# A change to a kernel

A Trainium2 kernel in raw Bass. Each change is traced through the code before it is run; then its result is given, and at the end why.

## The inputs

From the reference program:

~~~python
D_MODEL = 1024
BATCH = 1
SEQ = 1024
DEPTH = 1
GLA_HEADS = 4
GLA_DK = 64
GLA_DV = 128
GLA_RANK = 16
GLA_GATE_TEMP = 16.0
GLA_CHUNK = 64
GLA_WIDTH = GLA_HEADS * GLA_DV
DIFF_HEADS = 4
DIFF_DH = 64
DIFF_DV = 2 * DIFF_DH
DIFF_WIDTH = DIFF_HEADS * DIFF_DV
Q_BLOCK = 128
MIX_WIDTH = GLA_WIDTH + DIFF_WIDTH
REL_BUCKETS = 32
REL_MAX_DIST = 128
D_FF = 2816
CONV_WIDTH = 3
N_MOD = 6
EPS = 1e-6
IN_SIZES = (
    GLA_HEADS * GLA_DK,
    GLA_HEADS * GLA_DK,
    GLA_WIDTH,
    GLA_WIDTH,
    GLA_RANK,
    GLA_RANK,
    DIFF_HEADS * 2 * DIFF_DH,
    DIFF_HEADS * 2 * DIFF_DH,
    DIFF_WIDTH,
)
IN_TOTAL = sum(IN_SIZES)
_first_inputs = first_inputs
_narrow_inputs = first_inputs
DEPTH_2 = 2
GRID_W = 64
CTX_LEN = 256
MIX_WIDTH_2 = D_MODEL
S5_WIDTH = (3 * MIX_WIDTH_2) // 4
FNET_WIDTH = MIX_WIDTH_2 - S5_WIDTH
S5_H = 16
S5_GROUPS = S5_WIDTH // S5_H
S5_P = 64
FNET_GROUPS = 4
FNET_GW = FNET_WIDTH // FNET_GROUPS
POOL_WIDTH = MIX_WIDTH_2 // 2
CONV_K = 3
def setup_inputs(seed=0):
    out = dict(first_inputs(seed))
    for name, value in second_inputs(seed + 1).items():
        if name != "x":
            out[name + "_2"] = value
    return out
def setup_inputs(seed=0):
    import zlib
    import numpy as np
    out = dict(_drawn_inputs(seed))
    spreads = {}
    factors = {'diff_lambda_q1': 30.656,
     'diff_lambda_q2': 8.0,
     'ctx_2': 64.0,
     'c_ctx_2': 64.0,
     'norm_g_2': 8.0,
     'ada_b_2': 3.869,
     's5_lam_re_2': 64.0,
     's5_lam_im_2': 37.728,
     's5_log_step_2': 58.92,
     's5_b_re_2': 49.072,
     's5_b_im_2': 43.24,
     's5_c_re_2': 53.624,
     's5_c_im_2': 50.536,
     's5_d_2': 7.824,
     's5_glu_w_2': 2.905,
     's5_glu_b_2': 42.532,
     'pool_scale_2': 41.186,
     'final_g_2': 8.005}
    for name, (base, spread) in spreads.items():
        noise = np.random.default_rng([zlib.crc32(name.encode()), seed]).standard_normal(out[name].shape)
        drawn = base * np.exp(spread * noise) if base else spread * noise
        out[name] = __import__('jax').numpy.asarray(drawn.astype(out[name].dtype))
    for name, factor in factors.items():
        out[name] = (out[name] * factor).astype(out[name].dtype)
    return out
~~~

## The kernel

This version passes the check below. Parts that the changes do not touch are left out, as marked.

~~~python
import numpy as np
import concourse.bass as bass
from concourse import mybir
from contextlib import ExitStack
F32 = mybir.dt.float32
F32R = mybir.dt.float32r
ACT = mybir.ActivationFunctionType
ALU = mybir.AluOpType
P = 128
D = 1024
L = 1024
KD = D // P
# ... lines 13 to 82 left out
class Streams:
    def __init__(self, nc, ctx):
        self.staged = [ctx.enter_context(nc.sbuf_tensor(f"w_staged{s}", [P, D], F32)) for s in range(2)]
        self.hi = [ctx.enter_context(nc.sbuf_tensor(f"w_hi{s}", [P, D], F32R)) for s in range(2)]
        self.lo = [ctx.enter_context(nc.sbuf_tensor(f"w_lo{s}", [P, D], F32R)) for s in range(2)]
        self.loaded = [ctx.enter_context(nc.semaphore(f"w_loaded{s}")) for s in range(2)]
        self.hi_ready = ctx.enter_context(nc.semaphore("w_hi_ready"))
        self.split = ctx.enter_context(nc.semaphore("w_split"))
# ... lines 91 to 98 left out
def project(nc, st, name, weights, n, kb, rhs_hi, rhs_lo, tokens, evacuator, evacuate, store=None, before=(), beside=None, stats=None,
            after=None, ahead=(), tail=None, late=False, early=0, vector_low=False, warm=0, open_gate=None):
    base, loads, taken, ready = st.strips, tuple(st.loads), st.taken, st.ready
# ... lines 102 to 107 left out
    with ExitStack() as ctx:
# ... lines 109 to 115 left out
        def _(sp):
            def load(i):
                if i >= 2:
                    sp.wait_ge(st.split, base + i - 1)
                sp.dma_start(st.staged[i % 2][:, 0:widths[i]], units[i]).then_inc(st.loaded[i % 2], 16)
# ... lines 121 to 158 left out
        def _(act):
            def high(i):
# ... lines 161 to 163 left out
                nc.scalar.copy(st.hi[i % 2][:, 0:widths[i]], st.staged[i % 2][:, 0:widths[i]]).then_inc(st.hi_ready, 1)
# ... lines 165 to 199 left out
        def _(pool):
# ... lines 201 to 205 left out
            for i in () if vector_low else range(ready, len(units) - (late or stats is not None) if len(ahead) else n):
                pool.wait_ge(st.hi_ready, base + i + 1)
                nc.gpsimd.tensor_tensor(st.lo[i % 2][:, 0:widths[i]], st.staged[i % 2][:, 0:widths[i]],
                                        st.hi[i % 2][:, 0:widths[i]].bitcast(F32), ALU.subtract).then_inc(st.split, 1)
# ... lines 210 to 215 left out
        def _(dve):
            def low(i):
                dve.wait_ge(st.hi_ready, base + i + 1)
                nc.vector.tensor_tensor(st.lo[i % 2][:, 0:widths[i]], st.staged[i % 2][:, 0:widths[i]],
                                        st.hi[i % 2][:, 0:widths[i]].bitcast(F32), ALU.subtract).then_inc(st.split, 1)
# ... lines 221 to 287 left out
                    for k in range(kb):
                        products(i, k, pieces[1:])
                        if k == 0:
                            stats.early_sums(pe)
                        if k == 1:
                            stats.last_sums(pe, 0)
                        if k == 3:
                            stats.spread(pe, 0)
                    break
                if tail is not None and i == n - 1:
                    for piece in pieces:
                        for k in range(kb):
                            last = products(i, k, [piece])
                        if piece is pieces[0]:
                            last.then_inc(first_piece, 1)
                    last.then_inc(st.done, 1)
                    break
                for k in range(kb):
                    products(i, k)
    st.strips += n
    st.taken += n - (open_gate is not None)
    st.ready = len(ahead)
    st.late = late
    st.loads = [loads[0] + 16 * ((n + 1) // 2), loads[1] + 16 * (n // 2)]
def odd_mixer(nc, g, st, rhs_hi, rhs_lo, odd, proj, before, ahead, open_gate):
    S = 4
    PADDED = L + 16
    UNITS = ([("w_opc", s) for s in range(S)] + [u for j in range(S) for u in (("w_opc", S + j), ("w_ox", j))]
             + [("w_ob", j) for j in range(S)] + [("w_oz", k) for k in range(KD)])
    n = len(UNITS)
    units = [g.dram[w][j] for w, j in UNITS] + list(ahead)
    FIRST_Z = n - KD
    base, loads, taken = st.strips, tuple(st.loads), st.taken
    room = odd[:, 0:S, :].rearrange("p a t -> p (a t)")
    pad, win = room[:, 0:PADDED], [room[:, (1 + s) * PADDED:(2 + s) * PADDED] for s in range(2)]
    conv, inv = [odd[:, j, :] for j in range(S)], [odd[:, S + s, :] for s in range(S)]
    taps = lambda k, j: g.vecs[:, VEC["conv_w2"] + 4 * k + j:VEC["conv_w2"] + 4 * k + j + 1]
    with ExitStack() as ctx:
        pw = ctx.enter_context(nc.sbuf_tensor("pool_w", [P, S, P], F32))
        ps = [ctx.enter_context(nc.psum_tensor("ps_odd0", [P, L], F32)), open_gate.room]
        ps_pool = before.rms.last_ps
        loaded = ctx.enter_context(nc.semaphore("pool_loaded"))
        stepped = ctx.enter_context(nc.semaphore("pool_stepped"))
        pooled = ctx.enter_context(nc.semaphore("pooled"))
        multiplied = ctx.enter_context(nc.semaphore("pool_multiplied"))
        pool_taken = ctx.enter_context(nc.semaphore("pool_taken"))
        gated = ctx.enter_context(nc.semaphore("odd_gated"))
        block = ctx.enter_context(nc.Block())
        @block.sync
        def _(sp):
            sp.dma_start(pw[:, :, :], g.dram["pool_w"].rearrange("s p n -> p s n")).then_inc(loaded, 16)
            for s in range(S):
                sp.dma_start(inv[s], g.dram["pool_inv"][s:s + 1, :].to_broadcast([P, L])).then_inc(loaded, 16)
            for i in range(2, n + 2):
                sp.wait_ge(st.split, base + i - 1)
                sp.dma_start(st.staged[i % 2][:, :], units[i]).then_inc(st.loaded[i % 2], 16)
        @block.scalar
        def _(act):
            def silu(k):
                i = FIRST_Z + k
                act.wait_ge(st.done, base + i + 1)
                if k == 0:
                    act.wait_ge(st.evacuated, taken + FIRST_Z)
                nc.scalar.activation(odd[:, k, :], ps[i % 2][:, :], ACT.Silu).then_inc(gated, 1)
            def take_pool(s):
                act.wait_ge(multiplied, s + 1)
                at = VEC["pool_scale"] + s
                nc.scalar.mul(proj[:, s, :], ps_pool[:, :], g.vecs[:, at:at + 1]).then_inc(pool_taken, 1)
            def high(i):
                act.wait_ge(st.loaded[i % 2], loads[i % 2] + 16 * (i // 2) + 16)
                act.wait_ge(st.done, base + i - 1)
                nc.scalar.copy(st.hi[i % 2][:, :], st.staged[i % 2][:, :]).then_inc(st.hi_ready, 1)
            before.scalar(act)
            for i in range(2, n):
                high(i)
                if 7 <= i < 7 + S:
                    take_pool(i - 7)
                if i - 2 >= FIRST_Z:
                    silu(i - 2 - FIRST_Z)
            silu(KD - 2)
# ... lines 368 to 374 stand in the diff
        @block.tensor
        def _(pe):
            def products(i, k):
                for part, (w, r) in enumerate(((st.hi, rhs_hi), (st.hi, rhs_lo), (st.lo, rhs_hi))):
                    for a in range(0, L, BANK):
                        last = nc.tensor.matmul(ps[i % 2][:, a:a + BANK], w[i % 2][:, k * P:(k + 1) * P], r[:, k, a:a + BANK],
                                                start=(k == 0 and part == 0), stop=(k == KD - 1 and part == 2))
                if k == KD - 1:
                    last.then_inc(st.done, 1)
            def pool_product(s):
                pe.wait_ge(pooled, s + 1)
                if s == 0:
                    pe.wait_ge(loaded, 16 * (S + 1))
                else:
                    pe.wait_ge(pool_taken, s)
                for a in range(0, L, BANK):
                    last = nc.tensor.matmul(ps_pool[:, a:a + BANK], pw[:, s, :], proj[:, s, a:a + BANK], start=True, stop=True)
                last.then_inc(multiplied, 1)
            before.products(pe, ps, 0, 1)
            for i in range(2, n):
                pe.wait_ge(st.split, base + i + 1)
                if i < FIRST_Z + 2:
                    pe.wait_ge(st.evacuated, taken + i - 1)
                else:
                    pe.wait_ge(gated, i - 1 - FIRST_Z)
                for k in range(KD):
                    products(i, k)
                if 5 <= i < 5 + S:
                    pool_product(i - 5)
        @block.vector
        def _(dve):
            count = 0
            def then(instruction):
                nonlocal count
                count += 1
                instruction.then_inc(stepped, 1)
                dve.wait_ge(stepped, count)
            def take_out(i):
                w, j = UNITS[i]
                here = ps[i % 2][:, :]
                dve.wait_ge(st.done, base + i + 1)
                if w == "w_opc":
                    nc.vector.tensor_copy(proj[:, j, :], here).then_inc(st.evacuated, 1)
                elif w == "w_ox":
                    dve.wait_ge(st.evacuated, taken + i)
                    nc.vector.tensor_tensor(proj[:, S + j, :], here, proj[:, S + j, :], ALU.mult).then_inc(st.evacuated, 1)
                else:
                    to = proj[:, S + j, :] if S + j < KD - 1 else odd[:, KD - 1, :]
                    nc.vector.tensor_tensor(to, here, conv[j], ALU.mult).then_inc(st.evacuated, 1)
            def windows(s):
                w = POOL_WINDOWS[s]
                dve.wait_ge(st.evacuated, taken + s + 1)
                then(nc.vector.tensor_copy(pad[:, 8:8 + L], proj[:, s, :]))
                have, m, width, slot = pad, 1, PADDED, 0
                while m < w:
                    then(nc.vector.tensor_tensor(win[slot][:, 0:width - m], have[:, 0:width - m], have[:, m:width], ALU.add))
                    have, width, m, slot = win[slot], width - m, 2 * m, 1 - slot
                first = 8 - w // 2
                mean = win[slot][:, 0:L]
                then(nc.vector.tensor_tensor(mean, have[:, first:first + L], inv[s], ALU.mult))
                nc.vector.tensor_tensor(proj[:, s, :], mean, proj[:, s, :], ALU.subtract).then_inc(pooled, 1)
                dve.wait_ge(pooled, s + 1)
            def convolve(j):
                cx, c = proj[:, S + j, :], conv[j]
                dve.wait_ge(st.evacuated, taken + S + 2 * j + 2)
                then(nc.vector.tensor_scalar(c, cx, taps(1, j), None, ALU.mult))
                then(nc.vector.scalar_tensor_tensor(c[:, 1:L], cx[:, 0:L - 1], taps(0, j), c[:, 1:L], ALU.mult, ALU.add))
# ... lines 442 to 447 stand in the diff
            for i in range(1, FIRST_Z):
                if i > 1:
                    take_out(i)
                if 1 <= i <= S:
                    windows(i - 1)
                if S + 1 <= i < 3 * S and (i - S) % 2:
                    convolve((i - S) // 2)
            for k in range(KD - 1):
                dve.wait_ge(gated, k + 1)
                if k < S:
                    dve.wait_ge(pool_taken, k + 1)
                nc.vector.tensor_tensor(odd[:, k, :], odd[:, k, :], proj[:, k, :], ALU.mult)
    st.strips += n
    st.ready = len(ahead)
    st.late = True
    st.taken += FIRST_Z
    st.loads = [loads[0] + 16 * (n // 2), loads[1] + 16 * (n // 2)]
class Store:
    def __init__(self, nc, ctx, name, tokens, to, back=None, left_open=None):
        self.places = [ctx.enter_context(nc.sbuf_tensor(f"{name}_place{s}", [P, tokens], F32)) for s in range(2)]
        self.stored = [(left_open or ctx).enter_context(nc.semaphore(f"{name}_stored{s}")) for s in range(2)]
        self.to, self.back, self.left_open = to, back, left_open is not None
class Norms:
    def __init__(self, nc, ctx):
        self.gained = ctx.enter_context(nc.semaphore("norm_gained"))
        self.squared = ctx.enter_context(nc.semaphore("norm_squared"))
        self.added = ctx.enter_context(nc.semaphore("norm_added"))
        self.summed = ctx.enter_context(nc.semaphore("norm_summed"))
        self.rooted = ctx.enter_context(nc.semaphore("norm_rooted"))
        self.inverted = ctx.enter_context(nc.semaphore("norm_inverted"))
        self.spread = ctx.enter_context(nc.semaphore("norm_spread"))
        self.placed = ctx.enter_context(nc.semaphore("norm_placed"))
        self.scaled = ctx.enter_context(nc.semaphore("norm_scaled"))
        self.hi_ready = ctx.enter_context(nc.semaphore("norm_hi_ready"))
        self.split = ctx.enter_context(nc.semaphore("norm_split"))
        self.half_out = ctx.enter_context(nc.semaphore("norm_half_out"))
        self.half_squared = ctx.enter_context(nc.semaphore("norm_half_squared"))
        self.half_scaled = ctx.enter_context(nc.semaphore("norm_half_scaled"))
        self.half_high = ctx.enter_context(nc.semaphore("norm_half_high"))
        self.half_split = ctx.enter_context(nc.semaphore("norm_half_split"))
        self.h_out = ctx.enter_context(nc.semaphore("half_norm_out"))
        self.h_squared = ctx.enter_context(nc.semaphore("half_norm_squared"))
        self.h_summed = ctx.enter_context(nc.semaphore("half_norm_summed"))
        self.h_meant = ctx.enter_context(nc.semaphore("half_norm_meant"))
        self.h_rooted = ctx.enter_context(nc.semaphore("half_norm_rooted"))
        self.h_inverted = ctx.enter_context(nc.semaphore("half_norm_inverted"))
        self.h_spread = ctx.enter_context(nc.semaphore("half_norm_spread"))
        self.n_halved = 0
        self.n_half_out = 0
        self.n_half_split = 0
        self.n_half_scaled = 0
        self.n_added = 0
        self.n_strips = 0
        self.n_norms = 0
        self.n_gains = 0
        self.n_placed = 0
        self.n_scaled = 0
        self.n_split = 0
def strip(x, k):
    return x[:, bass.ds(k, 1), :].rearrange("p a t -> p (a t)")
class Part:
    split0 = None
    halved = False
    def sync(self, sp):
        pass
    def scalar(self, act):
        pass
    def vector(self, dve):
        pass
    def gpsimd(self, pool):
        pass
    def tensor(self, pe):
        pass
    def reached(self, pe, k):
        pass
class InverseRms(Part):
    def __init__(self, nc, g, nm, ctx, name, x, kb, tokens, rstd=None, psum=None, squares=None, acc=None, cols=None, halved=False):
        self.nc, self.g, self.nm, self.x, self.kb = nc, g, nm, x, kb
        self.tiles = tokens // P
        self.sq = squares
# ... lines 528 to 692 left out
class SplitHalves(Part):
    def __init__(self, nc, g, nm, st, ctx, name, x, weight, scale, shift, hi, lo, rms, t):
        self.nc, self.g, self.nm, self.st, self.x, self.t, self.rms = nc, g, nm, st, x, t, rms
        self.gain = ctx.enter_context(nc.sbuf_tensor(f"gain_{name}", [P, whole_lines(KD)], F32))[:, 0:KD]
        self.weight, self.scale, self.shift, self.hi, self.lo = weight, scale, shift, hi, lo
# ... lines 698 to 713 left out
    def low_strip(self, dve, q):
        h, k = divmod(q, KD)
        at = self.rms.HALVES[h]
        dve.wait_ge(self.nm.hi_ready, self.split0 + q + 1)
        self.nc.vector.scalar_tensor_tensor(self.lo[:, k, at], self.place(q), self.shift[:, k:k + 1], self.hi[:, k, at].bitcast(F32),
                                            ALU.add, ALU.subtract).then_inc(self.nm.split, 1)
    def high_strip(self, act, q):
        h, k = divmod(q, KD)
        act.wait_ge(self.nm.scaled, self.scaled0 + q + 1)
        self.nc.scalar.activation(self.hi[:, k, self.rms.HALVES[h]], self.place(q), ACT.Identity, bias=self.shift[:, k:k + 1]).then_inc(self.nm.hi_ready, 1)
    def vector(self, dve):
        nc, nm, st = self.nc, self.nm, self.st
# ... lines 726 to 731 left out
        for q in range(1, 2 * KD):
            self.scale_strip(dve, q)
            if q == 1:
                dve.wait_ge(st.hi_ready, self.strips + 2)
                nc.vector.tensor_tensor(st.lo[1][:, :], st.staged[1][:, :], st.hi[1][:, :].bitcast(F32), ALU.subtract).then_inc(st.split, 1)
# ... lines 737 to 743 left out
    def scalar(self, act):
        st = self.st
        act.wait_ge(st.loaded[1], self.loaded + 16)
        act.wait_ge(st.done, self.strips)
        self.nc.scalar.copy(st.hi[1][:, :], st.staged[1][:, :]).then_inc(st.hi_ready, 1)
# ... lines 749 to 757 left out
        st, nc = self.st, self.nc
# ... lines 759 to 779 left out
class ScaleSplit(Part):
    def __init__(self, nc, g, nm, ctx, name, x, kb, weight, scale, shift, hi, lo, rstd, t, halved=False):
        self.nc, self.g, self.nm, self.x, self.kb, self.t, self.rstd = nc, g, nm, x, kb, t, rstd
        self.gain = ctx.enter_context(nc.sbuf_tensor(f"gain_{name}", [P, whole_lines(kb)], F32))[:, 0:kb]
        self.weight, self.scale, self.shift, self.hi, self.lo = weight, scale, shift, hi, lo
# ... lines 785 to 795 left out
    def apply(self, dve):
        nc, nm, t = self.nc, self.nm, self.t
        for k in range(self.kb + 1):
            if k == 0 and self.halved:
# ... lines 800 to 802 left out
                for a, ready, at, done in ((0, nm.half_high, self.half0 + 1, nm.half_split), (BANK, nm.hi_ready, self.split0 + 1, nm.split)):
                    dve.wait_ge(ready, at)
                    nc.vector.scalar_tensor_tensor(self.lo[:, 0, a:a + BANK], t[0][:, a:a + BANK], self.shift[:, 0:1],
                                                   self.hi[:, 0, a:a + BANK].bitcast(F32), ALU.add, ALU.subtract).then_inc(done, 1)
# ... lines 807 to 812 left out
            if k > self.halved:
                dve.wait_ge(nm.hi_ready, self.split0 + k)
                nc.vector.scalar_tensor_tensor(self.lo[:, k - 1, :], t[(k - 1) % 2], self.shift[:, k - 1:k], self.hi[:, k - 1, :].bitcast(F32),
                                               ALU.add, ALU.subtract).then_inc(nm.split, 1)
# ... lines 817 to 819 left out
    def scalar(self, act):
        if self.halved:
            for a, ready, at, done in ((0, self.nm.half_scaled, self.half_scaled0 + 1, self.nm.half_high),
                                       (BANK, self.nm.scaled, self.scaled0 + 1, self.nm.hi_ready)):
                act.wait_ge(ready, at)
                self.nc.scalar.activation(self.hi[:, 0, a:a + BANK], self.t[0][:, a:a + BANK], ACT.Identity, bias=self.shift[:, 0:1]).then_inc(done, 1)
        for k in range(self.halved, self.kb):
            act.wait_ge(self.nm.scaled, self.scaled0 + k + 1)
            self.nc.scalar.activation(self.hi[:, k, :], self.t[k % 2], ACT.Identity, bias=self.shift[:, k:k + 1]).then_inc(self.nm.hi_ready, 1)
# ... lines 829 to 846 left out
    def __init__(self, nc, g, nm, ctx, name, x, kb, weight, scale, shift, hi, lo, rms, t, summed=False, inverted=False, also=None):
        self.nm, self.rms, self.summed, self.inverted, self.also = nm, rms, summed, inverted, also
        self.split = ScaleSplit(nc, g, nm, ctx, name, x, kb, weight, scale, shift, hi, lo, rms.rstd, t, rms.halved)
# ... lines 850 to 875 left out
class SplitParts(Part):
    def __init__(self, nc, nm, x, kb, hi, lo, halved=False, open_gate=None):
        self.open_gate = open_gate
        self.nc, self.nm, self.x, self.kb, self.hi, self.lo = nc, nm, x, kb, hi, lo
# ... lines 880 to 882 left out
    def scalar(self, act, behind_first=None):
        if self.halved:
            for a, done in ((0, self.nm.half_high), (BANK, self.nm.hi_ready)):
                self.nc.scalar.copy(self.hi[:, 0, a:a + BANK], self.x[:, 0, a:a + BANK]).then_inc(done, 1)
        for k in range(self.halved, self.kb):
            if self.open_gate is not None and k == self.open_gate.k:
                act.wait_ge(self.open_gate.multiplied, 1)
            self.nc.scalar.copy(self.hi[:, k, :], self.x[:, k, :]).then_inc(self.nm.hi_ready, 1)
# ... lines 891 to 894 left out
    def vector(self, dve, behind_first=None):
        if self.halved:
            for a, ready, at, done in ((0, self.nm.half_high, self.half0 + 1, self.nm.half_split),
                                       (BANK, self.nm.hi_ready, self.split0 + 1, self.nm.split)):
                dve.wait_ge(ready, at)
                self.nc.vector.tensor_tensor(self.lo[:, 0, a:a + BANK], self.x[:, 0, a:a + BANK], self.hi[:, 0, a:a + BANK].bitcast(F32),
                                             ALU.subtract).then_inc(done, 1)
        for k in range(self.halved, self.kb):
            dve.wait_ge(self.nm.hi_ready, self.split0 + k + 1)
            self.nc.vector.tensor_tensor(self.lo[:, k, :], self.x[:, k, :], self.hi[:, k, :].bitcast(F32),
                                         ALU.subtract).then_inc(self.nm.split, 1)
# ... lines 906 to 911 left out
        self.nc, self.st, self.k, self.ps, self.function, self.bias, self.out, self.other = nc, st, k, ps, function, bias, out, other
# ... lines 913 to 967 left out
class S5Parameters:
# ... lines 969 to 1001 left out
        for to, name in ((self.b_in, "s5_b"), (self.par[:, 2 * GROUPS * SH:4 * GROUPS * SH], "s5_c")):
# ... lines 1003 to 1030 left out
    def exponential(self, dve, x, to):
# ... lines 1032 to 1034 left out
        self.then(dve, v.tensor_scalar(t0, t0, self.ROUND, None, ALU.subtract))
# ... lines 1036 to 1049 left out
    def angles(self, dve):
# ... lines 1051 to 1053 left out
        self.then(dve, v.tensor_scalar(turns, turns, self.ROUND, None, ALU.subtract))
# ... lines 1055 to 1066 left out
    def raise_powers(self, dve):
# ... lines 1068 to 1070 left out
        for doubling, m in enumerate((1, 2, 4)):
# ... lines 1072 to 1078 left out
            self.then(dve, v.tensor_tensor(high[:, :, 0, :], a, b, ALU.subtract))
# ... lines 1080 to 1083 left out
    def factors(self, dve):
# ... lines 1085 to 1097 left out
        self.then(dve, v.tensor_tensor(f_im, f_im, t1, ALU.subtract))
# ... lines 1099 to 1123 left out
    def place_inputs(self, pool, half):
# ... lines 1125 to 1131 left out
        to, x, y, op = (("bb_re", b_re, b_im, ALU.subtract), ("bb_im", b_im, b_re, ALU.add))[half]
# ... lines 1133 to 1138 left out
def front(nc, g, st, nm, lam, x_in, mixed, cond):
    PIECES = 4
    HALF = KD // 2 * BANK
    with ExitStack() as ctx:
# ... lines 1143 to 1165 left out
        def _(sp):
# ... lines 1167 to 1176 left out
            for i in range(2):
                sp.dma_start(st.staged[i][:, :], g.dram["w_in"][FIRST_STRIPS[i]]).then_inc(st.loaded[i], 16)
        @block.scalar
        def _(act):
# ... lines 1181 to 1198 left out
            for i in range(2):
                act.wait_ge(st.loaded[i], 16)
                nc.scalar.copy(st.hi[i][:, :], st.staged[i][:, :]).then_inc(st.hi_ready, 1)
# ... lines 1202 to 1231 left out
        def _(dve):
# ... lines 1233 to 1243 left out
            for i in range(2):
                dve.wait_ge(st.hi_ready, i + 1)
                nc.vector.tensor_tensor(st.lo[i][:, :], st.staged[i][:, :], st.hi[i][:, :].bitcast(F32),
                                        ALU.subtract).then_inc(st.split, 1)
            dve.wait_ge(row_turned, PIECES)
            nc.vector.tensor_tensor(g.mod[:, 0:4 * PIECES, 0], mod[:, :, 0], g.vecs[:, VEC["b_ada"]:VEC["b_ada"] + 4 * PIECES], ALU.add)
def projections(nc, g, st, x_in, qk, fwd, mixed, kst_tok, decay, norm, hi, lo, cond, image_stored):
# ... lines 1251 to 1262 left out
    base, loads = st.strips, tuple(st.loads)
# ... lines 1264 to 1271 left out
    with ExitStack() as ctx:
# ... lines 1273 to 1304 left out
        def _(sp):
# ... lines 1306 to 1309 left out
            for i, (name, j) in enumerate(UNITS):
                if i >= READY:
                    sp.wait_ge(st.split, base + i - 1)
                    sp.dma_start(st.staged[i % 2][:, :], g.dram[name][j]).then_inc(st.loaded[i % 2], 16)
# ... lines 1314 to 1333 left out
        def _(act):
# ... lines 1335 to 1358 left out
            for i in range(READY, n):
                act.wait_ge(st.loaded[i % 2], loads[i % 2] + 16 * (i // 2) + 16)
                act.wait_ge(st.done, base + i - 1)
                nc.scalar.copy(st.hi[i % 2][:, :], st.staged[i % 2][:, :]).then_inc(st.hi_ready, 1)
# ... lines 1363 to 1370 left out
        def _(pool):
            for i in range(READY, n):
                pool.wait_ge(st.hi_ready, base + i + 1)
                nc.gpsimd.tensor_tensor(st.lo[i % 2][:, :], st.staged[i % 2][:, :], st.hi[i % 2][:, :].bitcast(F32),
                                        ALU.subtract).then_inc(st.split, 1)
# ... lines 1376 to 1448 left out
        def _(dve):
# ... lines 1450 to 1474 left out
            def first_half(r, s, d):
# ... lines 1476 to 1480 left out
                nc.vector.tensor_tensor(z, z, nab, ALU.subtract).then_inc(chained, 1)
# ... lines 1482 to 1490 left out
                nc.vector.tensor_tensor(by_chunk(kst), ends(d).unsqueeze(2).to_broadcast([P, NCHUNK, CHUNK]), by_chunk(cs),
                                        ALU.subtract).then_inc(chained, 1)
# ... lines 1493 to 1533 left out
    st.ready = 0
    st.loads = [loads[0] + 16 * ((n + 1) // 2), loads[1] + 16 * (n // 2)]
# ... lines 1536 to 1771 left out
def diff_lambda(nc, g, lam, ctx):
# ... lines 1773 to 1783 left out
    def vector(dve):
# ... lines 1785 to 1791 left out
        nc.vector.tensor_tensor(lam, dots[:, 0:1], dots[:, 1:2], ALU.subtract).then_inc(by_dve, 1)
# ... lines 1793 to 1795 left out
class Positions(Part):
# ... lines 1797 to 1803 left out
    def vector(self, dve):
# ... lines 1805 to 1809 left out
        v.tensor_tensor(high, part[:, 1:L], part[:, 0:L - 1], ALU.subtract).then_inc(by_dve, 1)
# ... lines 1811 to 1813 left out
        v.tensor_tensor(low, part[:, 1:L], part[:, 0:L - 1], ALU.subtract).then_inc(by_dve, 1)
# ... lines 1815 to 1822 left out
def general_bias(nc, g, image_stored):
# ... lines 1824 to 1826 left out
    with ExitStack() as ctx:
# ... lines 1828 to 1854 left out
        def _(dve):
            v = nc.vector
            uneven = dve.value_load(g.uneven[0:1, 0:1], min_val=0, max_val=1)
            with dve.If(uneven > 0):
# ... lines 1859 to 1868 left out
                v.tensor_tensor(rise[:, 1:HALF, :], table[:, HALF - 2::-1, :], table[:, HALF - 1:0:-1, :], ALU.subtract).then_inc(prepared, 1)
                v.tensor_tensor(rise[:, HALF, :], table[:, HALF + 1, :], table[:, 0, :], ALU.subtract).then_inc(prepared, 1)
                v.tensor_tensor(rise[:, HALF + 1:EDGES, :], table[:, HALF + 2:BUCKETS, :], table[:, HALF + 1:BUCKETS - 1, :],
                                ALU.subtract).then_inc(prepared, 1)
                dve.wait_ge(prepared, 12)
                for t in range(TT):
# ... lines 1875 to 1878 left out
                    v.tensor_scalar(rel[:, :], k_hi[:, :], q_hi[:, t:t + 1], 4096.0, ALU.subtract, ALU.mult).then_inc(by_dve, 1)
                    dve.wait_ge(by_dve, at + 1)
                    v.scalar_tensor_tensor(rel[:, :], k_lo[:, :], q_lo[:, t:t + 1], rel[:, :], ALU.subtract, ALU.add).then_inc(by_dve, 1)
# ... lines 1882 to 1892 left out
def diff_attention(nc, g, st, mixed, kd, vtok, lam, image_stored):
    N = HEADS * TT
    base, loads = st.strips, tuple(st.loads)
    with ExitStack() as ctx:
# ... lines 1897 to 1936 left out
        def _(sp):
            sp.wait_ge(image_stored, 16 * TT * HEADS)
            rows = g.dram["bias"].rearrange("h r k -> (h r) k")
            for n in range(N):
# ... lines 1941 to 1943 left out
                if 2 <= n < 4:
                    sp.dma_start(st.staged[n - 2][:, :], g.dram["w_out"][n - 2]).then_inc(st.loaded[n - 2], 16)
        @block.gpsimd
        def _(pool):
            for n in range(N):
# ... lines 1949 to 1953 left out
                if 8 <= n < 10:
                    pool.wait_ge(st.hi_ready, base + n - 7)
                    nc.gpsimd.tensor_tensor(st.lo[n - 8][:, :], st.staged[n - 8][:, :], st.hi[n - 8][:, :].bitcast(F32),
                                            ALU.subtract).then_inc(st.split, 1)
# ... lines 1958 to 2007 left out
        def _(act):
# ... lines 2009 to 2026 left out
            for n in range(N + 4):
# ... lines 2028 to 2038 left out
                if 4 <= n < 6:
                    act.wait_ge(st.loaded[n - 4], loads[n - 4] + 16)
                    nc.scalar.copy(st.hi[n - 4][:, :], st.staged[n - 4][:, :]).then_inc(st.hi_ready, 1)
# ... lines 2042 to 2048 left out
        def _(dve):
# ... lines 2050 to 2059 left out
            def join(n):
# ... lines 2061 to 2067 left out
                nc.vector.scalar_tensor_tensor(a[n % 2][:, :], e[n % 2][:, 1, :], ratio[:, n:n + 1], e[n % 2][:, 0, :],
                                               ALU.mult, ALU.subtract).then_inc(joined, 1)
# ... lines 2070 to 2111 left out
    st.ready = 2
# ... lines 2113 to 2132 left out
class StepMatrices:
# ... lines 2134 to 2189 left out
    def pool_first(self, pool, b):
        if b:
            pool.wait_ge(self.turned, b)
        self.product(pool, b, self.bp[:, 0], self.OPS * b, ("bb_re", "pw_b_re"), ("bb_im", "pw_b_im"), ALU.subtract, CT)
# ... lines 2194 to 2199 left out
    def pool_third(self, pool, b):
        self.product(pool, b, self.cp[:, 1], self.OPS * b + 9, ("c_re", "pw_x_neg"), ("c_im", "pw_x_re"), ALU.subtract, SLOTS)
# ... lines 2202 to 2298 left out
class SplitAhead:
# ... lines 2300 to 2305 left out
        self.room, self.hi = room[0:2], [r.bitcast(F32R) for r in room[2:4]]
# ... lines 2307 to 2327 left out
    def rest(self, dve, q):
        dve.wait_ge(self.high, q + 1)
        room = self.room[q % 2]
        self.nc.vector.tensor_tensor(room.bitcast(F32R), room, self.hi[q % 2].bitcast(F32), ALU.subtract).then_inc(self.low, 1)
# ... lines 2332 to 2334 left out
def gated_ffn(nc, g, st, x, hi, lo, ps_dn, before, t_gate, t_val, a_hi, a_lo, mats, ada, ahead, ps_up, context, into, early):
    base, loads = st.strips, tuple(st.loads)
# ... lines 2337 to 2351 left out
    with ExitStack() as ctx:
# ... lines 2353 to 2366 left out
        def _(sp):
            ada.load(sp, 0)
            ada.load(sp, 1)
            for i in range(2, n + 2):
                sp.wait_ge(st.split, base + i - 1)
                sp.dma_start(st.staged[i % 2][:, :], units[i]).then_inc(st.loaded[i % 2], 16)
# ... lines 2373 to 2390 left out
        def _(pool):
            pool.wait_ge(before.nm.h_inverted, 2 * before.rms.n0 + 2)
            mats.make_skip(pool)
            for i in range(2, n + 2):
                pool.wait_ge(st.hi_ready, base + i + 1)
                nc.gpsimd.tensor_tensor(st.lo[i % 2][:, :], st.staged[i % 2][:, :], st.hi[i % 2][:, :].bitcast(F32),
                                        ALU.subtract).then_inc(st.split, 1)
# ... lines 2398 to 2492 left out
        def _(act):
            def high(i):
                act.wait_ge(st.loaded[i % 2], loads[i % 2] + 16 * (i // 2) + 16)
                act.wait_ge(st.done, base + i - 1)
                nc.scalar.copy(st.hi[i % 2][:, :], st.staged[i % 2][:, :]).then_inc(st.hi_ready, 1)
# ... lines 2498 to 2543 left out
        def _(dve):
# ... lines 2545 to 2570 left out
            for j in range(KF):
# ... lines 2572 to 2593 left out
                nc.vector.tensor_tensor(a_lo[j % 2][:, :], t_val[:, :], a_hi[j % 2][:, :].bitcast(F32), ALU.subtract).then_inc(a_low, 1)
# ... lines 2595 to 2603 left out
    st.ready = len(ahead)
    st.loads = [loads[0] + 16 * (n // 2), loads[1] + 16 * (n // 2)]
# ... lines 2606 to 2729 left out
class SplitContext(Part):
    def __init__(self, nc, ctx, xc, hi, lo):
        self.nc, self.xc, self.hi, self.lo = nc, xc, hi, lo
# ... lines 2733 to 2739 left out
    def gpsimd(self, pool):
        for i in range(2):
            pool.wait_ge(self.high, i + 1)
            self.nc.gpsimd.tensor_tensor(self.half(self.lo, i), self.half(self.xc, i), self.half(self.hi, i).bitcast(F32),
                                         ALU.subtract).then_inc(self.low, 1)
# ... lines 2745 to 2751 left out
def scan_and_outputs(nc, g, f, st, u, hist, hi, lo, over_hi, over_lo, back, bt_loaded):
# ... lines 2753 to 2755 left out
    base, loads, taken = st.strips, tuple(st.loads), st.taken
# ... lines 2757 to 2796 left out
    with ExitStack() as ctx:
# ... lines 2798 to 2830 left out
        def _(sp):
            def weights(i, s):
                sp.dma_start(st.staged[s][:, :], g.dram["w_fz"][i]).then_inc(st.loaded[s], 16)
# ... lines 2834 to 2847 left out
            for i in range(2):
                sp.wait_ge(st.split, base + n - 1 + i)
                sp.dma_start(st.staged[i][:, 0:width], g.dram["w_glu"][i]).then_inc(st.loaded[i], 16)
# ... lines 2851 to 2883 left out
        def _(pool):
            for i in range(S, n):
                pool.wait_ge(st.hi_ready, base + i + 1)
# ... lines 2887 to 2892 left out
            for i in range(2):
                pool.wait_ge(st.hi_ready, base + n + i + 1)
                nc.gpsimd.tensor_tensor(st.lo[i][:, 0:width], st.staged[i][:, 0:width], st.hi[i][:, 0:width].bitcast(F32),
                                        ALU.subtract).then_inc(st.split, 1)
# ... lines 2897 to 2990 left out
        def _(act):
            def high(i, s, turn, width=D):
                act.wait_ge(st.loaded[s], turn * 16 + (loads[s] + 32))
                act.wait_ge(st.done, i + (base - 1))
                nc.scalar.copy(st.hi[s][:, 0:width], st.staged[s][:, 0:width]).then_inc(st.hi_ready, 1)
# ... lines 2996 to 3045 left out
        def _(dve):
# ... lines 3047 to 3080 left out
            def fold(i):
                even, odd = ps_y[:, i, 1:HALF], odd_part[:, i, :]
                nc.vector.tensor_tensor(yf[i][:, 1:HALF], even, odd, ALU.add).then_inc(folded, 1)
                nc.vector.tensor_tensor(yf[i][:, HALF + 1:L][:, ::-1], even, odd, ALU.subtract).then_inc(folded, 1)
# ... lines 3085 to 3093 left out
    st.ready = 2
    st.taken += n
    st.loads = [loads[0] + 16 * (n // 2), loads[1] + 16 * (n // 2)]
class LoadGelu(Part):
    def __init__(self, nc, g, nm, ctx, ya, hi, lo):
        self.nc, self.g, self.nm, self.ya, self.hi, self.lo = nc, g, nm, ya, hi, lo
# ... lines 3100 to 3111 left out
    def scalar(self, act):
        for k in range(K5):
            act.wait_ge(self.loaded[k], 16)
            for c, done in ((slice(0, NLAT // 2), self.nm.half_high), (slice(NLAT // 2, NLAT), self.nm.hi_ready)) if k == 0 else (
                    (slice(0, NLAT), self.nm.hi_ready),):
                self.nc.scalar.copy(self.plain(self.hi, k)[:, c, :], self.in_order(k)[:, c, :]).then_inc(done, 1)
    def low(self, k, c):
        return self.nc.vector.tensor_tensor(self.plain(self.lo, k)[:, c, :], self.in_order(k)[:, c, :],
                                            self.plain(self.hi, k)[:, c, :].bitcast(F32), ALU.subtract)
    def vector(self, dve):
        dve.wait_ge(self.nm.half_high, self.half0 + 1)
        self.low(0, slice(0, NLAT // 2)).then_inc(self.nm.half_split, 1)
        dve.wait_ge(self.nm.hi_ready, self.split0 + 1)
        self.low(0, slice(NLAT // 2, NLAT)).then_inc(self.nm.split, 1)
        for k in range(1, K5):
            dve.wait_ge(self.nm.hi_ready, self.split0 + k + 1)
# ... lines 3128 to 3219 left out
        st = Streams(nc, whole)
        st.g, st.nm = g, nm
# ... lines 3222 to 3269 left out
            a_hi, a_lo = ([tile(ctx, f"ff_{n}{s}", [P, L], F32R) for s in range(2)] for n in ("hi", "lo"))
# ... lines 3271 to 3503 left out
~~~

## The check

Each version is built for the chip and then run in the instruction-level simulator with its race detector on. The run must end, and the outputs must be finite and agree with the reference within bounds. A version can fail by a data race, a semaphore race, a deadlock, NaN or inf, wrong values, a read of memory that it has not written, or a refusal by the build. The simulator fills memory that was never written with NaN and refuses most reads of bytes that still belong to an earlier tile.

## Change 1, to the kernel above

~~~diff
--- before.py
+++ after.py
@@ -368,7 +368,8 @@
             high(n)
         @block.gpsimd
         def _(pool):
-            for i in range(2, n + 1):
+            pool.wait_ge(st.split, base + 3)
+            for i in range(3, n + 1):
                 pool.wait_ge(st.hi_ready, base + i + 1)
                 nc.gpsimd.tensor_tensor(st.lo[i % 2][:, :], st.staged[i % 2][:, :], st.hi[i % 2][:, :].bitcast(F32),
                                         ALU.subtract).then_inc(st.split, 1)
@@ -442,6 +443,8 @@
                 then(nc.vector.scalar_tensor_tensor(c[:, 0:L - 1], cx[:, 1:L], taps(2, j), c[:, 0:L - 1], ALU.mult, ALU.add))
             before.vector(dve)
             take_out(0)
+            dve.wait_ge(st.hi_ready, base + 3)
+            nc.vector.tensor_tensor(st.lo[0][:, :], st.staged[0][:, :], st.hi[0][:, :].bitcast(F32), ALU.subtract).then_inc(st.split, 1)
             take_out(1)
             then(nc.vector.memset(pad, 0.0))
             dve.wait_ge(loaded, 16 * (S + 1))
~~~

### Trace

1. Hunk one, Pool queue of `odd_mixer`: the loop starts at 3 instead of 2, behind a new `pool.wait_ge(st.split, base + 3)`. Hunk two, Vector queue: between `take_out(0)` and `take_out(1)` a wait `st.hi_ready, base + 3` and a subtract writing `st.lo[0]` from `st.staged[0]` and `st.hi[0]`, incrementing `st.split`. Semaphores touched: `split`, `hi_ready`. Buffers: slot 0 of the three weight buffers, [128, 1024] each.

2. Count of increments. S = 4 and KD = 8, so n = 4 + 8 + 4 + 8 = 24 and FIRST_Z = 16. Before, Pool gave strips 2..24, 23 increments. Now Vector gives one (strip 2) and Pool gives 3..24, 22 increments. The total is still 23, and the closing `st.strips += n` and `st.ready` need no adjustment.

3. Can `split` reach base+3 out of turn? Strip 1's low part is printed in `SplitHalves.vector`: `dve.wait_ge(st.hi_ready, self.strips + 2)` then a subtract incrementing `split`. It runs in `before.vector(dve)`, earlier on the same Vector queue. The new increment is thus the second from Vector and moves base+2 to base+3. Pool's first increment follows the wait for base+3, and so makes base+4. Two engines increment, but the added Pool wait orders them. Without it, strip 3 on Pool would need only `hi_ready` base+4, which implies nothing about Vector's strip 2; that suspicion is closed by the added line.

4. Operands read by the new instruction. Sync at i=2 waits `split` base+1 and loads `staged[0]`. `high(2)` waits `loaded[0]` at loads[0]+32 and `done` at base+1, copies into `hi[0]`, and increments `hi_ready` to base+3. Vector waits exactly that, so both the DMA and the Scalar copy have landed.

5. Is `lo[0]` still being read by strip 0's matmuls? `take_out(0)` holds `dve.wait_ge(st.done, base + 1)`, and `high(2)` also waited for it. Matmuls complete in program order per the Trainium skill's TensorE page, so the increment on strip 0's last product covers its earlier ones. The inner order of `before.products` is in left-out lines, but the old Pool write relied on the same count through `hi_ready`; no earlier write time is claimed than `done` base+1.

6. Later reuse of slot 0. Sync at i=4 waits `split` base+3, so the load over `staged[0]` follows Vector's read. `high(4)` waits `done` base+3; strip 2's products wait `pe.wait_ge(st.split, base + 3)`, so `hi[0]` is rewritten after the subtract. Pool at i=4 waits `hi_ready` base+5, which implies `done` base+3, so `lo[0]` is free.

7. Could the longer Vector chain form a cycle? Vector needs `hi_ready` base+3; Scalar gives it after `before.scalar(act)`, the strip 2 load and `done` base+1. Those need strip 0 and `before.vector`, which precedes the new wait on Vector. `take_out(1)` comes after the new instruction, yet PE strip 2 needs only `evacuated` taken+1, from `take_out(0)`, plus `split` base+3. Strip 3 needs taken+2, from `take_out(1)`, which needs `done` base+2, the second printed argument strip of `before.products(pe, ps, 0, 1)`. `high(3)` waits `done` base+2 and the load of strip 3, which waits `split` base+2. No edge leads back to Vector's waiting instruction.

8. Middle and last trips. Pool i=12: waits `hi_ready` base+13, `high(12)` having waited `done` base+11, then makes `split` base+13. Last: i=24 waits `hi_ready` base+25 from `high(n)`, making `split` base+25. Sync i=25 waits base+24. These chains are those of before.

9. Legality of the new operands. Output is F32R in SBUF, inputs float32 views in SBUF, the same form as the strip 1 subtract in `SplitHalves.vector`. All operands start at partition 0, so no differing quadrants arise. PSUM is not touched. Neighbours on Vector: `take_out(0)` writes `proj[:, 0, :]`, and `take_out(1)` reads `ps[1]` and writes `proj[:, 1, :]`; neither overlaps slot 0 of the weights. Sharing ports with Pool costs time only.

10. The riskiest new access is Vector's write of `lo[0]` over strip 0's weights; `done` base+1 in `take_out(0)` closes it. The riskiest count is the handover of `split` between Vector and Pool, closed by `pool.wait_ge(st.split, base + 3)`. Values are the same subtraction. The forecast is a pass, with small doubt left for the unprinted parts of `before`.

Verdict before the run: it passes the check (chance of passing: 94 in 100).

### Result

The version passed the check.

## Why change 1 passed

A near version failed with a semaphore race:

~~~text
SemaphoreRace: Pool (I-17668) increments semaphore 138:w_split from 132 to 133 and is not ordered after SP (I-17489)'s wait for it >= 132, which can be met by DVE (I-19032) (incremented it to 132) and also by this update: on hardware the wait may pass after either.
~~~

From that version to this one:

~~~diff
--- before.py
+++ after.py
@@ -369,4 +369,5 @@
         @block.gpsimd
         def _(pool):
+            pool.wait_ge(st.split, base + 3)
             for i in range(3, n + 1):
                 pool.wait_ge(st.hi_ready, base + i + 1)
~~~

The change splits the increments of `w_split` between two engines: Vector makes strip 2's, and Pool makes them from strip 3 on. The weak place is the value base+3. Sync waits for it at i=4, `sp.wait_ge(st.split, base + i - 1)`, before it loads over `staged[0]`, which Vector's subtract reads.

Strip 3's low part on Pool needs `hi_ready` at base+4. `high(3)` gives that after `done` base+2 and the load of strip 3, neither of which follows Vector's strip 2 subtract.

The near version lacks only `pool.wait_ge(st.split, base + 3)`. Its message has DVE reaching 132 and Pool going from 132 to 133, with SP's wait for 132 open to either. Sync's wait for base+2 cannot be the one, because Pool's first increment needs the load that follows it. So 132 is base+3 and base is 129.

If Pool went first, its increment would make 132 and release Sync's load, and also the Tensor wait for strip 2, before `lo[0]` was written (not run in that order).

With the line, Pool cannot increment until Vector has made base+3. The message faults an increment that is ordered neither after a wait which it could also meet nor after the increments which that wait counts. The pass shows that ordering it after the other engine's increment, the one that meets the wait, is enough for the checker.

The trace in hindsight. The forecast was right. Step 3 decided it: it saw that `hi_ready` base+4 "implies nothing about Vector's strip 2", and that the added Pool wait supplies the order. The near version's message confirms that this was a real hazard. Recounted: Pool's loop 3..24 gives 22 increments plus one from Vector, 23 as before; the last makes base+25. Step 5 rests in part on the unprinted body of `before.products`, and step 7 on unprinted parts of `before.scalar` and `before.vector`. The pass settles for the checker the doubts about a cycle and about strip 0's reads of `lo[0]`; it settles nothing about a chip.

To carry over. When part of a counted series of increments moves to a second engine, check that the first increment left on the old engine is ordered after the moved one, or after each wait that counts the moved one. Look at each wait for the count in between, since either engine could otherwise meet it.
